# A change to a kernel

A Trainium2 kernel in raw Bass. Each change is traced through the code before it is run; then its result is given, and at the end why.

## The inputs

From the reference program:

~~~python
D_MODEL = 1024
BATCH = 1
SEQ = 256
DEPTH = 2
HEAD_DIM = 64
GROUP_WIDTH = D_MODEL // 2
GROUP_HEADS = GROUP_WIDTH // HEAD_DIM
RW_HEADS = GROUP_HEADS
RW_DIM = GROUP_WIDTH
DECAY_LORA = 64
AAA_LORA = 64
GATE_LORA = 128
RW_GN_EPS = 64e-5
MLA_HEADS = GROUP_HEADS
MLA_NOPE = HEAD_DIM
MLA_ROPE = HEAD_DIM // 2
MLA_V = HEAD_DIM
MLA_Q_RANK = D_MODEL // 4
MLA_KV_RANK = D_MODEL // 8
FOX_HEADS = GROUP_HEADS
FOX_DIM = GROUP_WIDTH
MOBA_HEADS = GROUP_HEADS
MOBA_DIM = GROUP_WIDTH
MOBA_BLOCK = 256
MOBA_TOPK = 3
MOBA_Q_CHUNK = 32
Q_BLOCK = 128
ROPE_THETA = 10000.0
NORM_EPS = 1e-6
D_FF = 256 * ((8 * D_MODEL // 3 + 255) // 256)
N_EXPERTS = 8
TOP_K = 2
D_EXPERT = 7 * D_MODEL // 2
RW_SIZES = (RW_DIM, RW_DIM, RW_DIM, DECAY_LORA, AAA_LORA, GATE_LORA)
RW_COLS = sum(RW_SIZES)
MLA_SIZES = (MLA_Q_RANK, MLA_KV_RANK, MLA_ROPE)
IN0_COLS = RW_COLS + sum(MLA_SIZES)
FOX_SIZES = (FOX_DIM, FOX_DIM, FOX_DIM, FOX_HEADS)
FOX_COLS = sum(FOX_SIZES)
D_MIX = D_MODEL
def setup_inputs(seed=0):
    out = dict(first_inputs(seed))
    for name, value in second_inputs(seed + 1).items():
        if name != "x":
            out[name + "_2"] = value
    return out
def setup_inputs(seed=0):
    import zlib
    import numpy as np
    out = dict(_drawn_inputs(seed))
    spreads = {}
    factors = {'rw_lnx_b_0': 2.743,
     'mla_qnorm_0': 2.702,
     'norm_gain_2': 4.323,
     'conv_b_2': 3.519,
     'gate_a_b_2': 35.868,
     'gate_x_b_2': 26.529}
    for name, (base, spread) in spreads.items():
        noise = np.random.default_rng([zlib.crc32(name.encode()), seed]).standard_normal(out[name].shape)
        drawn = base * np.exp(spread * noise) if base else spread * noise
        out[name] = __import__('jax').numpy.asarray(drawn.astype(out[name].dtype))
    for name, factor in factors.items():
        out[name] = (out[name] * factor).astype(out[name].dtype)
    return out
~~~

## The kernel

This version passes the check below. Parts that the changes do not touch are left out, as marked.

~~~python
from contextlib import ExitStack
import numpy as np
import concourse.bass as bass
from concourse import mybir
F32 = mybir.dt.float32
F32R = mybir.dt.float32r
BF16 = mybir.dt.bfloat16
I32 = mybir.dt.int32
ALU = mybir.AluOpType
ACT = mybir.ActivationFunctionType
AX_X = mybir.AxisListType.X
P = 128
T = 256
TT = T // P
D = 1024
DC = D // P
HD = 64
NH = 8
GW = NH * HD
GC = GW // P
E = 8
RING = 3
SLOT = 2048
SLOT_COLS = SLOT // DC
N_IN0, N_OUT, N_FFN, N_IN1 = 9, 4, 33, 12
FFN_STEPS = 11
MOE_STEPS = 14
MOE_SLOTS = 3 * MOE_STEPS
N_EARLY = N_IN0 + N_OUT + N_FFN + N_IN1 + N_OUT
N_MOE = E * MOE_SLOTS
N_IN2 = 14
N_LATE = 2 * (N_IN2 + N_OUT)
W_MOE = N_EARLY
W_LATE = N_EARLY + N_MOE
EPS = 1e-6
GN_EPS = 64e-5
NEG = -1e30
LAG = 3
NL = LAG + 2
LEVELS = (2, 4, 8, 16, 32, 64)
def rope_table(n_rot, theta, period, first=0):
    half = n_rot // 2
    inv = np.float32(theta) ** (-np.arange(0, n_rot, 2, dtype=np.float32) / np.float32(n_rot))
    ang = np.arange(T, dtype=np.float32)[None, :] * inv[:, None].astype(np.float32)
    cos, sin = np.ones((P, T), np.float32), np.zeros((P, T), np.float32)
    for f in range(P):
        if 0 <= f % period - first < n_rot:
            row = (f % period - first) % half
            cos[f], sin[f] = np.cos(ang[row]), np.sin(ang[row])
    return cos, sin
def rope_partner(n_rot, period, first=0):
    perm, half = np.zeros((P, P), np.float32), n_rot // 2
    for o in range(P):
        r = o % period - first
        if 0 <= r < half:
            perm[o + half, o] = -1.0
        elif half <= r < n_rot:
            perm[o - half, o] = 1.0
    return perm
# ... lines 60 to 73 left out
    count = ((gap >= 0) & (gap <= 128)) * 1.0 + ((gap >= 0) & (gap % 4 == 0)) + ((gap >= 0) & (gap % 16 == 0))
# ... lines 75 to 90 left out
PARAMS = dict(
# ... lines 92 to 95 left out
def program(nc, x_dram, const_dram, param_dram, w_dram, out_dram, const_at):
    ctx = ExitStack()
    with ctx:
        def sb(name, cols, dt=F32):
            return ctx.enter_context(nc.sbuf_tensor(name, [P, cols], dt))
        def sem(name):
            return ctx.enter_context(nc.semaphore(name))
        ring = sb("weight_ring", RING * SLOT)
        with nc.sbuf_tensor("rwkv_scratch", [P, 7168], F32) as scratch_b:
            pass
        whi = [sb(f"weights_high{i}", SLOT, F32R) for i in range(2)]
        wlo = [sb(f"weights_low{i}", SLOT, F32R) for i in range(2)]
        uhi_ = sb("operand_high", DC * T, F32R)
        ulo_ = sb("operand_low", DC * T, F32R)
# ... lines 110 to 112 left out
        cst = sb("constants", const_dram.shape[1])
        par = sb("parameters", param_dram.shape[1])
        tiny = sb("tiny", 192)
        zero16 = sb("zero16", P, BF16)
        passes_i = sb("expert_passes", 1, I32)
        ARENA = 15872
        with nc.sbuf_tensor("arena", [P, ARENA], F32) as arena:
            pass
        with ExitStack() as over:
            over.enter_context(nc.sbuf_tensor("arena_start", [P, ARENA - 2 * SLOT - 4 * 512], F32))
            whi.append(over.enter_context(nc.sbuf_tensor("weights_high2", [P, SLOT], F32R)))
            wlo.append(over.enter_context(nc.sbuf_tensor("weights_low2", [P, SLOT], F32R)))
            hhi = [over.enter_context(nc.sbuf_tensor(f"hidden_high{i}", [P, 512], F32R)) for i in range(2)]
            hlo = [over.enter_context(nc.sbuf_tensor(f"hidden_low{i}", [P, 512], F32R)) for i in range(2)]
        uT_ = sq_
        hT = hT_[:, :].rearrange("p (c t) -> p c t", c=DC)
        uT = sq_[:, :].rearrange("p (c t) -> p c t", c=DC)
        uhi = uhi_[:, :].rearrange("p (c t) -> p c t", c=DC)
        ulo = ulo_[:, :].rearrange("p (c t) -> p c t", c=DC)
# ... lines 132 to 135 left out
        def C(name):
            a, n = const_at[name]
            return cst[:, a:a + n]
        par_at, at = {}, 0
        for k, n in PARAMS.items():
            par_at[k] = (at, n)
            at += n
        def Pm(name):
            a, n = par_at[name]
            return par[:, a:a + n]
        def col(name, i):
            a, _ = par_at[name]
            return par[:, a + i:a + i + 1]
        class Arena:
            def __init__(self, start=0):
                self.at = start
            def take(self, n):
                a = self.at
                self.at += n
                assert self.at <= ARENA, self.at
                return arena[:, a:a + n]
        def chunks(ap, c):
            return ap.rearrange("p (c t) -> p c t", c=c)
        banks = [ctx.enter_context(nc.psum_tensor(f"bank{i}", [P, 512], F32)) for i in range(8)]
# ... lines 160 to 167 left out
        names = ("squares_ready", "std_ready", "u_half", "u_ready", "h_ready", "y_ready",
                 "zero_ready",
                 "lora_in", "kk_in", "decay_in", "exp_in", "exp_out", "keys_ready", "bonus_in",
                 "masked", "level_ct", "inv_update", "solve_x", "solve_u", "state_ready", "tok_ready",
                 "gn_in", "gn_sq", "gn_std", "gn_var", "kk_sq", "kk_std", "lru_arg",
                 "mla_sq", "mla_std", "mla_q", "mla_kv", "rope_in", "rope_done",
                 "nmax_ready", "exp_done", "rz_ready", "prob_ready",
                 "fox_z", "fox_e", "fox_d", "stick_z", "stick_l", "stick_n", "stick_arg", "stick_w",
                 "conv_done", "lru_gates", "lru_a", "lru_t", "lru_q", "lru_s", "lam_in", "lam_e", "lam_c",
                 "gate_raw", "gate_done",
                 "router_l", "router_e", "router_sel", "tok_major", "onehot", "onehot_g",
                 "moe_tab", "moe_gu", "moe_sig", "moe_hid", "moe_down", "moe_x", "moe_y", "moe_ytok",
                 "moe_gt", "moe_gtt", "moe_g", "moe_sc", "moe_add", "moe_end",
                 "act_hi", "act_lo", "moe_xh", "moe_h", "moe_tr", "moe_hh", "ffn_mid", "ffn_h", "ffn_hh", "moe_mid", "moe_act", "moe_vec", "ffn_gate", "ffn_gu", "ffn_sig", "ffn_hid", "ffn_down", "out_ready")
        S = {n: sem(n) for n in names}
        class Channel:
            def __init__(self, which, filled, freed):
                self.which, self.filled, self.freed, self.np, self.nc = which, filled, freed, 0, 0
            def claim(self, pe):
                n = self.np
                if n >= len(self.which):
                    pe.wait_ge(self.freed, n - len(self.which) + 1)
                return banks[self.which[n % len(self.which)]]
            def fill(self, ins):
                ins.then_inc(self.filled, 1)
                self.np += 1
                return self.np
            def take(self, eng):
                eng.wait_ge(self.filled, self.nc + 1)
                return banks[self.which[self.nc % len(self.which)]]
            def free(self, ins):
                ins.then_inc(self.freed, 1)
                self.nc += 1
                return self.nc
        A = Channel((0, 1, 6, 7), sem("psum_for_scalar"), sem("scalar_read_psum"))
        V = Channel((2, 3, 4, 5), sem("psum_for_vector"), sem("vector_read_psum"))
        class Step:
            def __init__(self, eng, chain):
                self.eng, self.chain, self.n, self.said = eng, chain, 0, {}
            def own(self, ins):
                self.n += 1
                ins.then_inc(self.chain, 1)
                self.eng.wait_ge(self.chain, self.n)
            def lone(self, ins):
                self.n += 1
                ins.then_inc(self.chain, 1)
            def settle(self):
                self.eng.wait_ge(self.chain, self.n)
            def say(self, ins, name):
                self.said[name] = self.said.get(name, 0) + 1
                ins.then_inc(S[name], 1)
            def wait_said(self, name):
                self.eng.wait_ge(S[name], self.said[name])
# ... lines 221 to 225 left out
        ATT = ar.at
# ... lines 227 to 249 left out
        KR = scratch_b[:, 2048:4096].rearrange("p (c a k t) -> p c a k t", c=GC, a=TT, k=2)
# ... lines 251 to 261 left out
        AT_A = arena[:, 0:14 * T]
# ... lines 263 to 268 left out
        AT = AT0.rearrange("p (h q s) -> p h q s", h=NH, q=4)
# ... lines 270 to 284 left out
        r1a, r1b = att_area[:, 0:2 * T], att_area[:, 2 * T:4 * T]
        am = Arena()
        ttok = am.take(TT * D).rearrange("p (a n) -> p a n", a=TT)
        lg = am.take(TT * E)
        big = am.take(TT * E * E)
        big2 = am.take(TT * E * E)
        rank, selm, ex, comb, posm = [am.take(TT * E) for _ in range(5)]
        cnt = am.take(E)
        table = am.take((2 * E + 1) * 4).rearrange("p (e k) -> p e k", e=2 * E + 1)
        cur = am.take(4)
        m0, den = am.take(TT), am.take(TT)
        mcnt = am.take(2)
        oh = am.take(TT * P).rearrange("p (a s) -> p a s", a=TT)
        ohg = am.take(TT * P).rearrange("p (a s) -> p a s", a=TT)
        ohgT = am.take(T)
        xg = am.take(DC * P).rearrange("p (c s) -> p c s", c=DC)
        ysl = am.take(D)
        sigb = [am.take(2 * T) for _ in range(2)]
        gtmp = [am.take(2 * T) for _ in range(2)]
        hf = [am.take(2 * T) for _ in range(2)]
        assert am.at <= ARENA - 2 * SLOT - 4 * 512
        ah = Arena()
        hq = chunks(ah.take(GC * T), GC)
        hk = chunks(ah.take(GC * T), GC)
        hv = ah.take(TT * GW).rearrange("p (a n) -> p a n", a=TT)
        hq2_ = ah.take(2 * GC * T)
        hq2 = hq2_.rearrange("p (q c t) -> p q c t", q=2, c=GC)
        gsig = chunks(hq2_, DC)
        gate = chunks(ah.take(DC * T), DC)
        bx = chunks(ah.take(2 * T), 2)
# ... lines 315 to 323 left out
        zb, zl, zw = [az.take(4 * 384).rearrange("p (h n) -> p h n", h=4) for _ in range(3)]
        assert max(ah.at, a1.at) <= ARENA - (NL + 4) * 384
        lam_t = tiny[:, 16:80]
        nmx = tiny[:, 80:96].rearrange("p (n k) -> p n k", k=2)
# ... lines 328 to 331 left out
        def slot(i):
            return ring[:, (i % RING) * SLOT:(i % RING + 1) * SLOT]
# ... lines 334 to 375 left out
        def _(pe):
            wn = [0, 0]
            def mm(out, lhsT, rhs, start=True, stop=True):
                return pe.matmul(out, lhsT, rhs, start=start, stop=stop, skip_group_check=True)
            def mm3(out, lhs, rhs, start, stop):
                mm(out, lhs[0], rhs[0], start=start, stop=False)
                mm(out, lhs[0], rhs[1], start=False, stop=False)
                return mm(out, lhs[1], rhs[0], start=False, stop=stop)
            def tr(out, in_):
                return pe.transpose(out, in_, C("ident"))
            def parts(n, bufs, inner):
                return [x[n % bufs][:, :].rearrange("p (c n) -> p c n", c=inner) for x in (whi, wlo)]
            halves = [0, 0]
            def operand_split():
                halves[0] += 2
                halves[1] += 1
                pe.wait_ge(S["act_lo"], halves[1])
            def second_half(c):
                if c == DC // 2 and halves[1] < halves[0]:
                    halves[1] += 1
                    pe.wait_ge(S["act_lo"], halves[1])
            def project(ch, late=0):
                n = wn[late]
                pe.wait_ge(split[late], n + 1)
                h, l = parts(n, 2, DC)
                bank = ch.claim(pe)[:, :].rearrange("p (j t) -> p j t", j=2)
                for j in range(2):
                    cols = slice(j * P, (j + 1) * P)
                    for c in range(DC):
                        second_half(c)
                        last = mm3(bank[:, j, :], (h[:, c, cols], l[:, c, cols]), (uhi[:, c, :], ulo[:, c, :]), c == 0, c == DC - 1)
                consumed[late, n] = (ch.filled, ch.fill(last))
                wn[late] += 1
            def project_tok(ch, late=0):
                n = wn[late]
                pe.wait_ge(split[late], n + 1)
                h, l = parts(n, 2, DC)
                bank = ch.claim(pe)[:, :].rearrange("p (a n) -> p a n", a=TT)
                for a in range(TT):
                    rows = slice(a * P, (a + 1) * P)
                    for c in range(DC):
                        second_half(c)
                        last = mm3(bank[:, a, :], (uhi[:, c, rows], ulo[:, c, rows]), (h[:, c, :], l[:, c, :]), c == 0, c == DC - 1)
                consumed[late, n] = (ch.filled, ch.fill(last))
                wn[late] += 1
            def norm(k):
                bank = A.claim(pe)
                for c in range(DC):
                    if c % 4 == 0:
                        pe.wait_ge(S["squares_ready"], 2 * k + c // 4 + 1)
                    last = mm(bank[:, 0:T], C("ones"), sq[:, c, :], start=(c == 0), stop=(c == DC - 1))
                A.fill(last)
# ... lines 428 to 448 left out
            def head_scores(q2, k):
                def go(h, bank):
                    q = q2[:, h % 2, h // 2, :]
                    mm(bank[:, 0:P], q[:, 0:P], k[:, h // 2, 0:P])
                    return mm(bank[:, P:P + T], q[:, P:T], k[:, h // 2, :])
                return go
            def rope(x, n, which):
                for c in range(0, n, 2):
                    bank = V.claim(pe)
                    V.fill(mm(bank[:, :], C(f"partner_{which}"), x[:, c:c + 2, :]))
# ... lines 459 to 494 left out
            def mla_scores(h, bank):
                mm(bank[:, 0:P], qh[:, h, 0:P], kh[:, h, 0:P])
                return mm(bank[:, P:P + T], qh[:, h, P:T], kh[:, h, :])
# ... lines 498 to 599 left out
            def out_projection(k, late=0):
                operand_split()
                for _ in range(N_OUT):
                    project(V, late)
# ... lines 604 to 624 left out
            def ffn_down(k, ahead, step):
                pe.wait_ge(split[0], ahead + (k + 1))
                h, l = parts(k, 2, 2)
                hh, hl = chunks(hhi[step % 2][:, :], 2), chunks(hlo[step % 2][:, :], 2)
                for f in range(2):
                    for c in range(DC):
                        cols = slice(c * P, (c + 1) * P)
                        last = mm3(banks[4 + c // 2][:, (c % 2) * T:(c % 2 + 1) * T], (h[:, f, cols], l[:, f, cols]),
                                   (hh[:, f, :], hl[:, f, :]), False, False)
                last.then_inc(S["ffn_down"], 1)
# ... lines 635 to 666 left out
            def fox_scores(h, bank):
                q = fq2[:, h % 2, h // 2, :]
                for lo, q0, nk in ((0, 0, P), (P, P, T)):
                    o = bank[:, lo:lo + nk]
                    mm(o, q[:, q0:q0 + P], fk[:, h // 2, 0:nk], stop=False)
                    last = mm(o, pick[:, h:h + 1].broadcast_to([P, P]), fnd[:, 0:nk], start=False)
                return last
# ... lines 674 to 686 left out
            for a in range(TT):
                for c4 in range(2):
# ... lines 689 to 691 left out
                    A.fill(last)
            pe.wait_ge(S["router_sel"], 1)
            bank = V.claim(pe)
            mm(bank[:, 0:E], C("mask4")[:, 0:P], selm[:, 0:E])
# ... lines 696 to 703 left out
            def moe_up(k, ahead, half, g):
                pe.wait_ge(split[0], ahead + (k + 1))
                h, l = parts(k, 3, DC)
                for c in range(DC):
                    last = mm3(banks[half][:, g * T:(g + 1) * T], (xhi[:, c, :], xlo[:, c, :]), (h[:, c, :], l[:, c, :]),
                               c == 0, c == DC - 1)
                if g:
                    last.then_inc(S["moe_gu"], 1)
            def moe_turn(count, half):
                pe.wait_ge(S["moe_h"], count)
                for f in range(2):
                    last = tr(banks[3][:, f * P:(f + 1) * P], hf[half][:, f * P:(f + 1) * P])
                last.then_inc(S["moe_tr"], 1)
            def moe_down(k, ahead, count, half):
                pe.wait_ge(S["moe_hid"], count)
                pe.wait_ge(split[0], ahead + (k + 1))
                h, l = parts(k, 3, 2)
                for f in range(2):
                    rows = slice(f * P, (f + 1) * P)
                    for o in range(2):
                        cols = slice(o * 512, (o + 1) * 512)
                        last = mm3(banks[4 + o][:, :], (hhi[half][:, rows], hlo[half][:, rows]), (h[:, f, cols], l[:, f, cols]),
                                   False, False)
                last.then_inc(S["moe_down"], 1)
            mm(banks[4][:, :], zero16[:, :], zero16[:, 0:1].broadcast_to([P, 512])).then_inc(S["moe_down"], 1)
            def gather(count):
                pe.wait_ge(S["onehot"], count)
                for c4 in range(2):
                    for c in range(4):
                        for a in range(TT):
                            cc = 4 * c4 + c
                            last = mm(banks[6 + c4][:, c * P:(c + 1) * P], ttok[:, a, cc * P:(cc + 1) * P], oh[:, a, :],
                                      start=(a == 0), stop=(a == 1))
                last.then_inc(S["moe_g"], 1)
            def open_outputs():
                for o in range(2):
                    mm(banks[4 + o][:, :], zero16[:, :], zero16[:, 0:1].broadcast_to([P, 512]), stop=False)
            gather(1)
            open_outputs()
            with pe.Fori(0, passes) as ps:
                with pe.Fori(0, E) as e:
                    ex_n = pe.snap(ps * E + e)
                    pe.wait_ge(S["moe_x"], ex_n + 1)
                    slots_n = pe.snap(ex_n * MOE_SLOTS)
                    steps_n = pe.snap(ex_n * MOE_STEPS)
                    k0 = N_EARLY
                    moe_up(k0, slots_n, 0, 0)
                    moe_up(k0 + 1, slots_n, 0, 1)
                    def step(k, slots_, steps_, s):
                        moe_up(k, slots_, (s + 1) % 2, 0)
                        moe_turn(steps_ + (s + 1), s % 2)
                        moe_up(k + 1, slots_, (s + 1) % 2, 1)
                        moe_down(k + 2, slots_, steps_ + (s + 1), s % 2)
                    with pe.Fori(0, (MOE_STEPS - 2) // 2) as it:
                        slots_i = pe.snap(slots_n + it * 6)
                        steps_i = pe.snap(steps_n + it * 2)
                        for s in range(2):
                            step(k0 + 2 + 3 * s, slots_i, steps_i, s)
                    s = MOE_STEPS - 2
                    step(k0 + 2 + 3 * s, slots_n, steps_n, s)
                    moe_turn(steps_n + MOE_STEPS, 1)
                    gather(ex_n + 2)
                    pe.wait_ge(S["onehot_g"], ex_n + 1)
                    for a in range(TT):
                        last = tr(banks[2][:, a * P:(a + 1) * P], ohg[:, a, :])
                    last.then_inc(S["moe_gt"], 1)
                    moe_down(k0 + MOE_SLOTS - 1, slots_n, steps_n + MOE_STEPS, 1)
                    pe.wait_ge(S["moe_ytok"], ex_n + 1)
                    for c2 in range(4):
                        bank = banks[c2]
                        for c in range(2):
                            cc = 2 * c2 + c
                            last = mm(bank[:, c * T:(c + 1) * T], ysl[:, cc * P:(cc + 1) * P], ohgT)
                        last.then_inc(S["moe_sc"], 1)
                    open_outputs()
                    pe.wait_ge(S["moe_add"], ex_n * 4 + 2)
            pe.wait_ge(S["moe_end"], 1)
            norm(4)
            for l in range(2):
                norm(5 + l)
                operand_split()
                for kind in ("q", "q", "k", "k", "v", "v", "g", "g", "x", "g", "q", "k", "v", "g"):
                    if kind == "v":
                        project_tok(A, 1)
                    else:
# ... lines 789 to 822 left out
        def _(act):
            st = Step(act, sem("scalar_step"))
            def a_(out, in_, f, **kw):
                return act.activation(out, in_, f, **kw)
            def evac(dst, width=512):
                bank = A.take(act)
                A.free(a_(dst, bank[:, 0:width], ACT.Copy))
            def hi(n, late=0):
                lands = late_landed if late else landed
                act.wait_ge(lands[n % RING], 16 * (n // RING + 1))
                if n >= 2:
                    act.wait_ge(*consumed[late, n - 2])
                a_(whi[n % 2][:, :], slot(n), ACT.Copy).then_inc(high[late], 1)
            def operand_hi(src, norm_k=None):
                for half, ready in enumerate(("u_half", "u_ready")):
                    if norm_k is not None:
                        act.wait_ge(S[ready], norm_k + 1)
                    cols = slice(half * 4 * T, (half + 1) * 4 * T)
                    st.say(a_(uhi_[:, cols], src[:, cols], ACT.Copy), "act_hi")
            def split_heads(q2):
                bank = A.take(act)
                b3 = bank[:, :].rearrange("p (c t) -> p c t", c=2)
                st.lone(a_(q2[0:HD, 0], b3[0:HD], ACT.Copy))
                A.free(a_(q2[HD:P, 1], b3[HD:P], ACT.Copy))
            def norm(k, h_done):
                if h_done:
                    act.wait_ge(S["h_ready"], h_done)
                for c4 in range(2):
                    st.say(a_(sq[:, 4 * c4:4 * c4 + 4, :], hT[:, 4 * c4:4 * c4 + 4, :], ACT.Square), "squares_ready")
                bank = A.take(act)
                A.free(a_(rstd(), bank[:, 0:T], ACT.Sqrt, scale=1.0 / D, bias=epscol))
                done["norm", k] = A.nc
            def rstd():
                return yc_[:, 0:T]
# ... lines 857 to 861 left out
            def attention(n0):
                done["attention", n0] = A.nc
                for i in range(NH + LAG):
                    if i >= LAG:
                        evac(PTs[(i - LAG) % 4], 384)
                    if i < NH:
                        n = n0 + i
                        act.wait_ge(S["nmax_ready"], n + 1)
                        st.lone(a_(Lg[i % NL][:, 0:P], Lg[i % NL][:, 0:P], ACT.Exp, bias=nmx[:, i, 0:1], accum_out=zsum[:, i, 0:1]))
                        st.say(a_(Lg[i % NL][:, P:384], Lg[i % NL][:, P:384], ACT.Exp, bias=nmx[:, i, 1:2], accum_out=zsum[:, i, 1:2]), "exp_done")
# ... lines 872 to 961 left out
            def loop_hi(k, turns, bufs):
                act.wait_ge(landed[k % RING], turns * 16 + 16 * (k // RING + 1))
                a_(whi[k % bufs][:, :], slot(k), ACT.Copy).then_inc(high[0], 1)
            w0 = N_IN0 + N_OUT
            with act.Fori(0, FFN_STEPS // 2) as it:
# ... lines 967 to 1003 left out
            for a in range(TT):
                for c4 in range(2):
                    evac(ttok[:, a, c4 * 512:(c4 + 1) * 512])
            act.wait_ge(S["router_l"], 1)
            st.say(a_(ex, ex, ACT.Exp), "router_e")
            act.wait_ge(flag_ready, 1)
            passes = act.value_load(passes_i[0:1, 0:1], min_val=1, max_val=2)
            k0 = N_EARLY
            def gathered(count):
                act.wait_ge(S["moe_g"], count)
                a_(uhi_[:, 0:512], banks[6][:, :], ACT.Copy).then_inc(S["moe_act"], 1)
                a_(uhi_[:, 512:1024], banks[7][:, :], ACT.Copy).then_inc(S["moe_xh"], 1)
            act.wait_ge(S["moe_down"], 1)
            loop_hi(k0, 0, 3)
            loop_hi(k0 + 1, 0, 3)
            gathered(1)
            with act.Fori(0, passes) as ps:
                with act.Fori(0, E) as e:
                    ex_n = act.snap(ps * E + e)
                    slots_t = act.snap(ex_n * (MOE_SLOTS // RING))
                    steps_n = act.snap(ex_n * MOE_STEPS)
                    act.wait_ge(S["moe_down"], steps_n + 1)
                    loop_hi(k0 + 2, slots_t, 3)
                    def step(k, turns, steps_, s, ahead):
                        act.wait_ge(S["moe_gu"], steps_ + (s + 1))
                        a_(sigb[s % 2][:, 0:T], banks[s % 2][:, 0:T], ACT.Sigmoid).then_inc(S["moe_sig"], 1)
                        loop_hi(k, turns, 3)
                        act.wait_ge(S["moe_down"], steps_ + (s + 1))
                        loop_hi(k + 1, turns, 3)
                        act.wait_ge(S["moe_tr"], steps_ + (s + 1))
                        a_(hhi[s % 2][:, 0:T], banks[3][:, 0:T], ACT.Copy).then_inc(S["moe_hh"], 1)
                        if ahead:
                            loop_hi(k + 2, turns, 3)
                    with act.Fori(0, (MOE_STEPS - 2) // 2) as it:
                        turns_i = act.snap(slots_t + it * 2)
                        steps_i = act.snap(steps_n + it * 2)
                        for s in range(2):
                            step(k0 + 3 + 3 * s, turns_i, steps_i, s, True)
                    step(k0 + MOE_SLOTS - 3, slots_t, steps_n, MOE_STEPS - 2, False)
                    act.wait_ge(S["moe_gu"], steps_n + MOE_STEPS)
                    a_(sigb[1][:, 0:T], banks[1][:, 0:T], ACT.Sigmoid).then_inc(S["moe_sig"], 1)
                    loop_hi(k0 + MOE_SLOTS - 1, slots_t, 3)
                    loop_hi(k0 + MOE_SLOTS, slots_t, 3)
                    act.wait_ge(S["moe_tr"], steps_n + MOE_STEPS)
                    a_(hhi[1][:, 0:T], banks[3][:, 0:T], ACT.Copy).then_inc(S["moe_hh"], 1)
                    gathered(ex_n + 2)
                    act.wait_ge(S["moe_down"], steps_n + MOE_STEPS)
                    loop_hi(k0 + MOE_SLOTS + 1, slots_t, 3)
                    act.wait_ge(S["moe_gt"], ex_n + 1)
                    a_(ohgT, banks[2][:, 0:T], ACT.Copy).then_inc(S["moe_act"], 1)
                    act.wait_ge(S["moe_down"], steps_n + (MOE_STEPS + 1))
                    a_(ysl[:, 0:512], banks[4][:, :], ACT.Copy).then_inc(S["moe_act"], 1)
                    a_(ysl[:, 512:1024], banks[5][:, :], ACT.Copy).then_inc(S["moe_ytok"], 1)
            hi(0, 1)
            hi(1, 1)
            norm(4, 4)
            for l in range(2):
                norm(5 + l, 5 + l)
                operand_hi(uT_, 5 + l)
                wl = l * (N_IN2 + N_OUT)
                for i, (dst, n) in enumerate(((hq, 0), (hq, 2), (hk, 0), (hk, 2), (hv, 0), (hv, 1), (gate, 0), (gate, 2),
                               (bx, 0), (gate, 4), (cq2, 0), (ck, 0), (cv, 0), (gate, 6))):
                    if dst is cq2:
                        split_heads(cq2)
                        hi(wl + 2 + i, 1)
                        continue
                    bank = A.take(act)
                    if dst is hv or dst is cv:
                        A.free(a_(dst[:, :, n * T:(n + 1) * T], bank[:, :].rearrange("p (a n) -> p a n", a=TT), ACT.Copy))
                    elif dst is gate:
                        st.lone(a_(gsig[:, n:n + 2, :], bank[:, :], ACT.Sigmoid))
                        A.free(a_(dst[:, n:n + 2, :], bank[:, :], ACT.Copy))
                    else:
                        A.free(a_(dst[:, n:n + 2, :], bank[:, :], ACT.Copy))
                    hi(wl + 2 + i, 1)
                st.settle()
# ... lines 1080 to 1112 left out
        def _(dve):
# ... lines 1114 to 1123 left out
            def norm(k, a_count, dst=None, name="u_ready"):
                dst = uT if dst is None else dst
                dve.wait_ge(A.freed, a_count)
                st.own(dve.reciprocal(rstd, rstd))
                for c in range(DC):
                    ins = stt(dst[:, c, :], hT[:, c, :], col("gains", k * DC + c), rstd, ALU.mult, ALU.mult)
                    if c == DC - 1:
                        st.say(ins, name)
                    elif c == DC // 2 - 1:
                        st.say(ins, "u_half")
                    else:
                        st.lone(ins)
                st.settle()
            def lo(n, late=0):
                dve.wait_ge(high[late], n + 1)
                tt(wlo[n % 2][:, :], slot(n), whi[n % 2][:, :].bitcast(F32), ALU.subtract).then_inc(split[late], 1)
            def operand_lo(src):
                for half in range(2):
                    cols = slice(half * 4 * T, (half + 1) * 4 * T)
                    dve.wait_ge(S["act_hi"], st.said.get("act_lo", 0) + 1)
                    st.say(tt(ulo_[:, cols], src[:, cols], uhi_[:, cols].bitcast(F32), ALU.subtract), "act_lo")
            def attention(n0, scale, mask, y0):
                m384 = C(mask)
                for i in range(NH + LAG + 2):
# ... lines 1148 to 1177 left out
            def clear_halves(q2):
                st.lone(dve.memset(q2[HD:P, 0], 0.0))
                st.lone(dve.memset(q2[0:HD, 1], 0.0))
            def residual(ahead, late=0):
                for n in range(N_OUT):
                    if n:
                        lo_if(ahead + n - 1, late)
                    bank = V.take(dve)
                    ins = tt(hT[:, 2 * n:2 * n + 2, :], hT[:, 2 * n:2 * n + 2, :], bank[:, :], ALU.add)
                    V.free(ins)
                dve.wait_ge(V.freed, V.nc)
                st.say(dve.memset(tiny[:, 135:136], 0.0), "h_ready")
                lo_if(ahead + N_OUT - 1, late)
            def lo_if(n, late):
                if n < (N_LATE if late else N_EARLY):
                    lo(n, late)
# ... lines 1194 to 1352 left out
            def loop_lo(k, ahead, bufs):
                dve.wait_ge(high[0], ahead + (k + 1))
                tt(wlo[k % bufs][:, :], slot(k), whi[k % bufs][:, :].bitcast(F32), ALU.subtract).then_inc(split[0], 1)
            def ffn_step(s, n):
                dve.wait_ge(S["ffn_sig"], n)
                tt(gtmp[s], sigb[s], banks[s][:, :], ALU.mult).then_inc(S["ffn_mid"], 1)
                dve.wait_ge(S["ffn_mid"], n)
                tt(hf[s], gtmp[s], banks[2 + s][:, :], ALU.mult).then_inc(S["ffn_h"], 1)
                dve.wait_ge(S["ffn_h"], n)
                cp(hhi[s][:, :], hf[s]).then_inc(S["ffn_hh"], 1)
                dve.wait_ge(S["ffn_hh"], n)
                tt(hlo[s][:, :], hf[s], hhi[s][:, :].bitcast(F32), ALU.subtract).then_inc(S["ffn_hid"], 1)
            w0 = N_IN0 + N_OUT
            with dve.Fori(0, FFN_STEPS // 2) as it:
# ... lines 1367 to 1431 left out
            st.say(ts(selm, rank, 1.5, None, ALU.is_lt), "router_sel")
            st.wait_said("router_sel")
            dve.wait_ge(S["router_e"], 1)
            st.own(tt(comb, ex, selm, ALU.mult))
            c3 = comb.rearrange("p (a e) -> p a e", a=TT)
# ... lines 1437 to 1443 left out
            dve.wait_ge(V.freed, V.nc)
            st.own(ts(rank, selm, -1e4, 1e4, ALU.mult, ALU.add))
            st.own(tt(posm, posm, rank, ALU.add))
            for a in range(TT):
                st.lone(cp(table[:, 0:E, a], posm[:, a * E:(a + 1) * E]))
                st.lone(ts(table[:, E:2 * E, a], posm[:, a * E:(a + 1) * E], -float(P), None, ALU.add))
                st.lone(cp(table[:, 0:E, 2 + a], comb[:, a * E:(a + 1) * E]))
                st.lone(cp(table[:, E:2 * E, 2 + a], comb[:, a * E:(a + 1) * E]))
            st.lone(dve.memset(table[:, 2 * E:2 * E + 1, :], -1.0))
            st.own(dve.tensor_reduce(mcnt[:, 0:1], cnt, AX_X, ALU.max))
            st.own(ts(mcnt[:, 1:2], mcnt[:, 0:1], P + 0.5, 1.0, ALU.is_gt, ALU.add))
            cp(passes_i[:, :], mcnt[:, 1:2]).then_inc(flag_ready, 1)
            dve.wait_ge(flag_ready, 1)
            passes = dve.value_load(passes_i[0:1, 0:1], min_val=1, max_val=2)
            k0 = N_EARLY
            def choose(expert, count):
                cp(cur, table[:, bass.ds(expert, 1), :].rearrange("p o k -> p (o k)")).then_inc(S["moe_tab"], 1)
                dve.wait_ge(S["moe_tab"], count)
                ts(oh[:, 0, :], C("slot_iota"), cur[:, 0:1], None, ALU.is_equal).then_inc(S["moe_vec"], 1)
                ts(oh[:, 1, :], C("slot_iota"), cur[:, 1:2], None, ALU.is_equal).then_inc(S["onehot"], 1)
            def gathered(count):
                dve.wait_ge(S["moe_xh"], count)
                tt(ulo_[:, 0:512], banks[6][:, :], uhi_[:, 0:512].bitcast(F32), ALU.subtract).then_inc(S["moe_vec"], 1)
                tt(ulo_[:, 512:1024], banks[7][:, :], uhi_[:, 512:1024].bitcast(F32), ALU.subtract).then_inc(S["moe_x"], 1)
            choose(0, 1)
            loop_lo(k0, 0, 3)
            loop_lo(k0 + 1, 0, 3)
            gathered(1)
            with dve.Fori(0, passes) as ps:
                with dve.Fori(0, E) as e:
                    ex_n = dve.snap(ps * E + e)
                    dve.wait_ge(S["onehot"], ex_n + 1)
                    ts(ohg[:, 0, :], oh[:, 0, :], cur[:, 2:3], None, ALU.mult).then_inc(S["moe_vec"], 1)
                    ts(ohg[:, 1, :], oh[:, 1, :], cur[:, 3:4], None, ALU.mult).then_inc(S["onehot_g"], 1)
                    slots_n = dve.snap(ex_n * MOE_SLOTS)
                    steps_n = dve.snap(ex_n * MOE_STEPS)
                    loop_lo(k0 + 2, slots_n, 3)
                    def hidden(steps_, s):
                        n, h = steps_ + (s + 1), s % 2
                        dve.wait_ge(S["moe_sig"], n)
                        tt(gtmp[h][:, 0:T], sigb[h][:, 0:T], banks[h][:, 0:T], ALU.mult).then_inc(S["moe_mid"], 1)
                        dve.wait_ge(S["moe_mid"], n)
                        tt(hf[h][:, 0:T], gtmp[h][:, 0:T], banks[h][:, T:2 * T], ALU.mult).then_inc(S["moe_h"], 1)
                    def hidden_low(steps_, s):
                        n, h = steps_ + (s + 1), s % 2
                        dve.wait_ge(S["moe_hh"], n)
                        tt(hlo[h][:, 0:T], banks[3][:, 0:T], hhi[h][:, 0:T].bitcast(F32), ALU.subtract).then_inc(S["moe_hid"], 1)
                    with dve.Fori(0, (MOE_STEPS - 2) // 2) as it:
                        slots_i = dve.snap(slots_n + it * 6)
                        steps_i = dve.snap(steps_n + it * 2)
                        for s in range(2):
                            hidden(steps_i, s)
                            loop_lo(k0 + 3 + 3 * s, slots_i, 3)
                            loop_lo(k0 + 4 + 3 * s, slots_i, 3)
                            hidden_low(steps_i, s)
                            loop_lo(k0 + 5 + 3 * s, slots_i, 3)
                    hidden(steps_n, MOE_STEPS - 2)
                    loop_lo(k0 + MOE_SLOTS - 3, slots_n, 3)
                    choose(ex_n + 1, ex_n + 2)
                    loop_lo(k0 + MOE_SLOTS - 2, slots_n, 3)
                    hidden_low(steps_n, MOE_STEPS - 2)
                    hidden(steps_n, MOE_STEPS - 1)
                    loop_lo(k0 + MOE_SLOTS - 1, slots_n, 3)
                    hidden_low(steps_n, MOE_STEPS - 1)
                    loop_lo(k0 + MOE_SLOTS, slots_n, 3)
                    gathered(ex_n + 2)
                    loop_lo(k0 + MOE_SLOTS + 1, slots_n, 3)
                    for c2 in range(4):
                        bank = banks[c2]
                        dve.wait_ge(S["moe_sc"], ex_n * 4 + (c2 + 1))
                        tt(hT[:, 2 * c2:2 * c2 + 2, :], hT[:, 2 * c2:2 * c2 + 2, :], bank[:, :], ALU.add).then_inc(S["moe_add"], 1)
            st.say(dve.memset(tiny[:, 160:161], 0.0), "moe_end")
            st.say(dve.memset(tiny[:, 156:157], 0.0), "h_ready")
            lo(0, 1)
            lo(1, 1)
            norm(4, done["norm", 4], dst=hT, name="u_ready")
            st.wait_said("u_ready")
            st.say(dve.memset(tiny[:, 157:158], 0.0), "h_ready")
            for l in range(2):
# ... lines 1523 to 1529 left out
                L = lambda i: lam_t[:, 2 * i:2 * i + 2]
                st.own(ts(L(2), lam, -1.0, None, ALU.mult))
                st.say(tt(L(0), L(2), lam, ALU.max), "lam_in")
                dve.wait_ge(S["lam_e"], l + 1)
                st.own(ts(L(3), L(1), 2.0, None, ALU.add))
                st.own(dve.reciprocal(L(3), L(3)))
                st.own(tt(L(3), L(3), L(1), ALU.mult))
# ... lines 1537 to 1595 left out
        def _(pool):
            st = Step(pool, sem("pool_step"))
            for n in range(5 * NH):
                i = n % NH
                pool.wait_ge(S["rz_ready"], n + 1)
                st.lone(pool.tensor_scalar(Lg[i % NL][:, 0:P], Lg[i % NL][:, 0:P], rz[:, i, 0:1], 1.0, ALU.mult, ALU.mult))
                st.say(pool.tensor_scalar(Lg[i % NL][:, P:384], Lg[i % NL][:, P:384], rz[:, i, 1:2], 1.0, ALU.mult, ALU.mult), "prob_ready")
def kernel(**inputs):
# ... lines 1604 to 1606 left out
    def feature_major(v):
        return v.reshape(-1, P).T
    def slots(m):
        return m.reshape(DC, P, -1, SLOT_COLS).transpose(2, 1, 0, 3).reshape(-1, P, SLOT)
    def down_slots(m):
        return m.reshape(-1, 2, P, D).transpose(0, 2, 1, 3).reshape(-1, P, SLOT)
    def swiglu_slots(g, u, d):
        g, u, d = slots(g), slots(u), down_slots(d)
        order = [g[0], u[0]]
        for i in range(1, len(g)):
            order += [g[i], u[i], d[i - 1]]
        return np.stack(order + [d[-1]])
# ... lines 1619 to 1628 left out
    def uq():
        m = np.pad(w["mla_wuq_0"].reshape(256, NH, 96), ((0, 0), (0, 0), (0, 32)))
        return m.reshape(2, P, NH * P).transpose(1, 0, 2).reshape(P, -1)
    def ukv():
        m = w["mla_wukv_0"].reshape(P, NH, 128)
        k = np.pad(m[:, :, :64], ((0, 0), (0, 0), (0, 64)))
        return np.concatenate([k.reshape(P, NH * P), m[:, :, 64:].reshape(P, GW)], 1)
    def block_diagonal(m):
        out = np.zeros((P, 2, 2, P), np.float32)
        for l in range(2):
            for n in range(4):
                h = n % 2
                out[h * 64:h * 64 + 64, l, n // 2, h * 64:h * 64 + 64] = m[l, n]
        return out.reshape(P, -1)
    def rows(m):
        return m.reshape(DC, P, -1).transpose(1, 0, 2).reshape(P, -1)
# ... lines 1645 to 1661 left out
    const_at, at = {}, 0
# ... lines 1663 to 1671 left out
    args = [nc.dram_tensor(k, v.shape, F32, kind="ExternalInput").ap() for k, v in arrays.items()]
    out = nc.dram_tensor("out_dram", (P, DC * T), F32, kind="ExternalOutput").ap()
# ... lines 1674 to 1678 left out
~~~

## The check

Each version is built for the chip and then run in the instruction-level simulator with its race detector on. The run must end, and the outputs must be finite and agree with the reference within bounds. A version can fail by a data race, a semaphore race, a deadlock, NaN or inf, wrong values, a read of memory that it has not written, or a refusal by the build. The simulator fills memory that was never written with NaN and refuses most reads of bytes that still belong to an earlier tile.

## Change 1, to the kernel above

~~~diff
--- before.py
+++ after.py
@@ -119,7 +119,10 @@
         with nc.sbuf_tensor("arena", [P, ARENA], F32) as arena:
             pass
         with ExitStack() as over:
-            over.enter_context(nc.sbuf_tensor("arena_start", [P, ARENA - 2 * SLOT - 4 * 512], F32))
+            over.enter_context(nc.sbuf_tensor("arena_start", [P, ARENA - 2 * SLOT - 4 * 512 - 2 * D - T], F32))
+            yhi = over.enter_context(nc.sbuf_tensor("expert_out_high", [P, D], F32R))
+            ylo = over.enter_context(nc.sbuf_tensor("expert_out_low", [P, D], F32R))
+            ohT = over.enter_context(nc.sbuf_tensor("onehot_turned", [P, T], F32R))
             whi.append(over.enter_context(nc.sbuf_tensor("weights_high2", [P, SLOT], F32R)))
             wlo.append(over.enter_context(nc.sbuf_tensor("weights_low2", [P, SLOT], F32R)))
             hhi = [over.enter_context(nc.sbuf_tensor(f"hidden_high{i}", [P, 512], F32R)) for i in range(2)]
@@ -175,7 +178,7 @@
                  "fox_z", "fox_e", "fox_d", "stick_z", "stick_l", "stick_n", "stick_arg", "stick_w",
                  "conv_done", "lru_gates", "lru_a", "lru_t", "lru_q", "lru_s", "lam_in", "lam_e", "lam_c",
                  "gate_raw", "gate_done",
-                 "router_l", "router_e", "router_sel", "tok_major", "onehot", "onehot_g",
+                 "router_l", "router_e", "router_sel", "tok_major", "onehot", "moe_yhi", "moe_ohT",
                  "moe_tab", "moe_gu", "moe_sig", "moe_hid", "moe_down", "moe_x", "moe_y", "moe_ytok",
                  "moe_gt", "moe_gtt", "moe_g", "moe_sc", "moe_add", "moe_end",
                  "act_hi", "act_lo", "moe_xh", "moe_h", "moe_tr", "moe_hh", "ffn_mid", "ffn_h", "ffn_hh", "moe_mid", "moe_act", "moe_vec", "ffn_gate", "ffn_gu", "ffn_sig", "ffn_hid", "ffn_down", "out_ready")
@@ -295,14 +298,11 @@
         m0, den = am.take(TT), am.take(TT)
         mcnt = am.take(2)
         oh = am.take(TT * P).rearrange("p (a s) -> p a s", a=TT)
-        ohg = am.take(TT * P).rearrange("p (a s) -> p a s", a=TT)
-        ohgT = am.take(T)
-        xg = am.take(DC * P).rearrange("p (c s) -> p c s", c=DC)
-        ysl = am.take(D)
+        gslot = am.take(2)
         sigb = [am.take(2 * T) for _ in range(2)]
         gtmp = [am.take(2 * T) for _ in range(2)]
         hf = [am.take(2 * T) for _ in range(2)]
-        assert am.at <= ARENA - 2 * SLOT - 4 * 512
+        assert am.at <= ARENA - 2 * SLOT - 4 * 512 - 2 * D - T
         ah = Arena()
         hq = chunks(ah.take(GC * T), GC)
         hk = chunks(ah.take(GC * T), GC)
@@ -748,6 +748,12 @@
                     steps_n = pe.snap(ex_n * MOE_STEPS)
                     k0 = N_EARLY
                     moe_up(k0, slots_n, 0, 0)
+                    pe.wait_ge(S["moe_add"], ex_n * 4 + 4)
+                    for a in range(TT):
+                        tr(banks[2][:, a * P:(a + 1) * P], oh[:, a, :])
+                    for a in range(TT):
+                        last = mm(banks[2][:, T:T + 1], oh[:, a, :], cur[:, 2 + a:3 + a], start=(a == 0), stop=(a == TT - 1))
+                    last.then_inc(S["moe_gt"], 1)
                     moe_up(k0 + 1, slots_n, 0, 1)
                     def step(k, slots_, steps_, s):
                         moe_up(k, slots_, (s + 1) % 2, 0)
@@ -763,20 +769,18 @@
                     step(k0 + 2 + 3 * s, slots_n, steps_n, s)
                     moe_turn(steps_n + MOE_STEPS, 1)
                     gather(ex_n + 2)
-                    pe.wait_ge(S["onehot_g"], ex_n + 1)
-                    for a in range(TT):
-                        last = tr(banks[2][:, a * P:(a + 1) * P], ohg[:, a, :])
-                    last.then_inc(S["moe_gt"], 1)
                     moe_down(k0 + MOE_SLOTS - 1, slots_n, steps_n + MOE_STEPS, 1)
-                    pe.wait_ge(S["moe_ytok"], ex_n + 1)
+                    pe.wait_ge(S["moe_ytok"], ex_n * 2 + 2)
+                    pe.wait_ge(S["moe_ohT"], ex_n + 1)
                     for c2 in range(4):
                         bank = banks[c2]
                         for c in range(2):
                             cc = 2 * c2 + c
-                            last = mm(bank[:, c * T:(c + 1) * T], ysl[:, cc * P:(cc + 1) * P], ohgT)
+                            mm(bank[:, c * T:(c + 1) * T], yhi[:, cc * P:(cc + 1) * P], ohT[:, :], stop=False)
+                            last = mm(bank[:, c * T:(c + 1) * T], ylo[:, cc * P:(cc + 1) * P], ohT[:, :], start=False)
                         last.then_inc(S["moe_sc"], 1)
                     open_outputs()
-                    pe.wait_ge(S["moe_add"], ex_n * 4 + 2)
+                    pe.wait_ge(S["moe_add"], ex_n * 4 + 6)
             pe.wait_ge(S["moe_end"], 1)
             norm(4)
             for l in range(2):
@@ -1024,6 +1028,9 @@
                     steps_n = act.snap(ex_n * MOE_STEPS)
                     act.wait_ge(S["moe_down"], steps_n + 1)
                     loop_hi(k0 + 2, slots_t, 3)
+                    act.wait_ge(S["moe_gt"], ex_n + 1)
+                    a_(gslot[:, 0:1], banks[2][:, T:T + 1], ACT.Copy).then_inc(S["moe_act"], 1)
+                    a_(ohT[:, :], banks[2][:, 0:T], ACT.Copy).then_inc(S["moe_ohT"], 1)
                     def step(k, turns, steps_, s, ahead):
                         act.wait_ge(S["moe_gu"], steps_ + (s + 1))
                         a_(sigb[s % 2][:, 0:T], banks[s % 2][:, 0:T], ACT.Sigmoid).then_inc(S["moe_sig"], 1)
@@ -1049,11 +1056,9 @@
                     gathered(ex_n + 2)
                     act.wait_ge(S["moe_down"], steps_n + MOE_STEPS)
                     loop_hi(k0 + MOE_SLOTS + 1, slots_t, 3)
-                    act.wait_ge(S["moe_gt"], ex_n + 1)
-                    a_(ohgT, banks[2][:, 0:T], ACT.Copy).then_inc(S["moe_act"], 1)
                     act.wait_ge(S["moe_down"], steps_n + (MOE_STEPS + 1))
-                    a_(ysl[:, 0:512], banks[4][:, :], ACT.Copy).then_inc(S["moe_act"], 1)
-                    a_(ysl[:, 512:1024], banks[5][:, :], ACT.Copy).then_inc(S["moe_ytok"], 1)
+                    for o in range(2):
+                        a_(yhi[:, o * 512:(o + 1) * 512], banks[4 + o][:, :], ACT.Copy, scale=gslot[:, 0:1]).then_inc(S["moe_yhi"], 1)
             hi(0, 1)
             hi(1, 1)
             norm(4, 4)
@@ -1456,7 +1461,9 @@
             dve.wait_ge(flag_ready, 1)
             passes = dve.value_load(passes_i[0:1, 0:1], min_val=1, max_val=2)
             k0 = N_EARLY
-            def choose(expert, count):
+            def choose(expert, count, used=None):
+                if used is not None:
+                    dve.wait_ge(S["moe_gt"], used)
                 cp(cur, table[:, bass.ds(expert, 1), :].rearrange("p o k -> p (o k)")).then_inc(S["moe_tab"], 1)
                 dve.wait_ge(S["moe_tab"], count)
                 ts(oh[:, 0, :], C("slot_iota"), cur[:, 0:1], None, ALU.is_equal).then_inc(S["moe_vec"], 1)
@@ -1465,6 +1472,7 @@
                 dve.wait_ge(S["moe_xh"], count)
                 tt(ulo_[:, 0:512], banks[6][:, :], uhi_[:, 0:512].bitcast(F32), ALU.subtract).then_inc(S["moe_vec"], 1)
                 tt(ulo_[:, 512:1024], banks[7][:, :], uhi_[:, 512:1024].bitcast(F32), ALU.subtract).then_inc(S["moe_x"], 1)
+            dve.memset(tiny[:, 161:162], 0.0).then_inc(S["moe_add"], 4)
             choose(0, 1)
             loop_lo(k0, 0, 3)
             loop_lo(k0 + 1, 0, 3)
@@ -1472,9 +1480,6 @@
             with dve.Fori(0, passes) as ps:
                 with dve.Fori(0, E) as e:
                     ex_n = dve.snap(ps * E + e)
-                    dve.wait_ge(S["onehot"], ex_n + 1)
-                    ts(ohg[:, 0, :], oh[:, 0, :], cur[:, 2:3], None, ALU.mult).then_inc(S["moe_vec"], 1)
-                    ts(ohg[:, 1, :], oh[:, 1, :], cur[:, 3:4], None, ALU.mult).then_inc(S["onehot_g"], 1)
                     slots_n = dve.snap(ex_n * MOE_SLOTS)
                     steps_n = dve.snap(ex_n * MOE_STEPS)
                     loop_lo(k0 + 2, slots_n, 3)
@@ -1499,7 +1504,7 @@
                             loop_lo(k0 + 5 + 3 * s, slots_i, 3)
                     hidden(steps_n, MOE_STEPS - 2)
                     loop_lo(k0 + MOE_SLOTS - 3, slots_n, 3)
-                    choose(ex_n + 1, ex_n + 2)
+                    choose(ex_n + 1, ex_n + 2, ex_n + 1)
                     loop_lo(k0 + MOE_SLOTS - 2, slots_n, 3)
                     hidden_low(steps_n, MOE_STEPS - 2)
                     hidden(steps_n, MOE_STEPS - 1)
@@ -1508,6 +1513,11 @@
                     loop_lo(k0 + MOE_SLOTS, slots_n, 3)
                     gathered(ex_n + 2)
                     loop_lo(k0 + MOE_SLOTS + 1, slots_n, 3)
+                    for o in range(2):
+                        cols = slice(o * 512, (o + 1) * 512)
+                        dve.wait_ge(S["moe_yhi"], ex_n * 2 + (o + 1))
+                        stt(ylo[:, cols], banks[4 + o][:, :], gslot[:, 0:1], yhi[:, cols].bitcast(F32), ALU.mult, ALU.subtract)\
+                            .then_inc(S["moe_ytok"], 1)
                     for c2 in range(4):
                         bank = banks[c2]
                         dve.wait_ge(S["moe_sc"], ex_n * 4 + (c2 + 1))
~~~

### Trace

1. Hunks in order.
   - The arena overlay gains `yhi`, `ylo` (1024 columns each) and `ohT` (256), all F32R.
   - `onehot_g` goes; `moe_yhi` and `moe_ohT` come.
   - `ohg`, `ohgT`, `xg`, `ysl` go; `gslot` (2 columns) comes.
   - PE, start of an expert: wait on `moe_add`, two transposes of `oh` into bank 2, and a gate matmul into column 256 of bank 2.
   - PE, end of an expert: the old transposes go, waits use `moe_ytok` and `moe_ohT`, the scatter uses high and low parts, and the `moe_add` target is shifted by 4.
   - ACT: copies `gslot` and `ohT` early, and scales banks 4 and 5 into `yhi` late.
   - DVE: `choose` may wait on `moe_gt`, a memset adds 4 to `moe_add`, the `ohg` products go, and `stt` writes `ylo`.

2. Does the overlay fit? The overlay start shrinks by 2*1024+256 = 2304 columns, and the three tensors take exactly 2304, so `weights_high2` and later tensors keep their addresses. `yhi` starts at column 15872-4096-2048-2304 = 7424. The `am` total is 2048+16+128+128+80+8+68+4+4+2+256+2 = 2744, plus 3072 for `sigb`, `gtmp`, `hf`, giving 5816. The assertion holds, and no named MoE temporary overlaps the new tensors.

3. Who owns those bytes outside the MoE? Later, `bx` covers columns 7168 to 7680 and crosses `yhi`. Its ACT write follows `norm(4, 4)`, which waits for `h_ready`. DVE signals that after its last add, which waited for the last `moe_sc`, issued after PE's reads of `yhi`, `ylo`, `ohT`. Earlier mixer data in this region is finished before the FFN norms and router. `sigb` and its neighbours move to 2744..5816; the FFN's first write there follows its projection, whose norm follows the mixer. These transitions are closed by the phase dependencies.

4. Is `moe_add` counted correctly? It is 4 after the memset, then gains 4 per expert. At expert 0 the top wait is 4, met by the memset. Its end wait is 0*4+6, two adds, which frees banks 0 and 1. At expert 1 the top wait is 8, all four adds of expert 0. At expert 7 the values are 32 and 34; at ex_n 15 they are 64 and 66. All increments come from DVE, so one ordered stream meets each wait. The increment of 4 is the unusual feature: the Trainium skill's key constraints speak of increments by 1 for compute, while its DMA section speaks of larger amounts for DMA. No printed builder rule decides whether a compute increment of 4 is refused; this remains a modest risk.

5. Is bank 2 safe at the top? For expert 0, DVE waited `V.freed` before the memset, so earlier Vector reads of bank 2 are over. For expert 1, threshold 8 includes the third add, which read bank 2. PE then writes columns 0:256 and 256:257. ACT reads only after `moe_gt` = ex_n+1. The next writer is scatter `c2` = 2, behind `moe_ohT` = ex_n+1. The `ohT` copy follows the `gslot` copy on ACT's FIFO, with datapath work in order. The steps between use banks 0, 1, 3, 4, 5, 6, 7. No second engine meets PE in bank 2.

6. Does the gate matmul's start flag damage the transposes? The Trainium skill's PSUM page says `first_mm` clears written bits, not data. Columns 0:256 keep the transpose, and column 256 is overwritten by a = 0, then accumulated by a = 1. Output partition s is the sum over tokens of `oh[t,a,s] * cur[t,2+a]`, which is the gate of slot s. Both operands are F32 with K=128, M=128, N=1. An empty slot gets zero.

7. Can `cur` or `oh` be read before it is written, or replaced too soon? PE passed `gather(ex_n+1)`, waiting for `onehot` ex_n+1; that signal follows the `moe_tab` wait and the write of `cur`. The next `choose` waits for `moe_gt` ex_n+1, attached to PE's last gate matmul, after the gather and transposes. Expert 0 replaces them only after count 1; expert 7 after count 8. The removed `onehot` wait served only the removed products.

8. Does ACT read a stale `gslot` as its scale? The copy carries only `moe_act`, and ACT has no direct wait on it. Between copy and use, ACT issues `hhi` copies with `moe_hh`; DVE waits for these before `moe_hid`, PE waits for `moe_hid` before the final `moe_down`, and ACT waits for steps_n+15. The signal from the later ACT copy carries the earlier one through ACT's strict FIFO. DVE's read is behind `moe_yhi`, from a still later instruction. The next `gslot` write is behind a `moe_gt` that follows all DVE adds, hence after `stt`.

9. Output banks. ACT scales bank 4 (`moe_yhi` odd), then bank 5. DVE waits ex_n*2+1 before bank 4 and ex_n*2+2 before bank 5, so ACT and DVE are in different banks. PE waits `moe_ytok` ex_n*2+2: 2, 4, ..., 16 in the first pass. Only afterwards does `open_outputs` rewrite banks 4 and 5. `yhi` of the next expert is written after another `moe_down`, later on PE than the scatter.

10. Operand legality and values. `stt` has one PSUM input, one SBUF input and a `[P, 1]` scalar, giving y*g - `yhi`. Its argument order agrees with the norm use. ACT takes a per-partition SBUF scale; the Trainium skill permits pointer scales, though special operand handling for Copy leaves a small doubt. The scatter has both operands F32R; `ohT` is exact 0 or 1. `stop=False` then `start=False` sums high and low. For c = 1 the start flag clears bits after c = 0 has finished, leaving data intact. The result is the gated output per token, as before.

11. Can the waits form a cycle? At expert 1's top, PE needs split k0, produced by DVE before expert 0's adds, and `moe_add` 8, which needs no new PE work beyond expert 0's scatter. ACT waits for `moe_gt` only after high k0+2 is issued. At the end, DVE awaits `moe_yhi`; ACT first supplies high k0+43, which DVE's `loop_lo` consumes, then waits for PE's last `moe_down`. PE has its `moe_hid` and split from DVE lines earlier than `gathered`. The graph advances.

12. Remaining details: `tiny` column 161 lies within 192. The semaphore list grows by one, against the 256 on the core, of which some are reserved. `choose` reaches table index 16 at most, within 17 rows.

13. The riskiest new access is bank 2 at an expert's top, closed by `moe_add` ex_n*4+4 before PE and by `moe_gt` and `moe_ohT` around ACT. The `gslot` scale read is closed by the `moe_hh`, `moe_hid`, `moe_down` chain. Residual risk sits in the increment of 4 and the pointer scale on Copy. The forecast is a pass.

Verdict before the run: it passes the check (chance of passing: 80 in 100).

### Result

The version passed the check. It also gave the right result on a Trainium2 chip.

## Why change 1 passed

A near version failed with a data race:

~~~text
PsumBankConflict: PSUM bank conflict (core 0): PE WRITE(bank2) and the earlier DVE READ(bank2) both use PSUM bank 2, partitions 0-31, and nothing orders them: the earlier instruction is DVE instruction #631 and engine PE is only synchronized with DVE instructions through #630.
Prior Instruction I-7856 : DVE TensorTensor wait:S[moe_sc]>=R[DVE_tmp_7853] out=[dt.float32@hT_set+1024:[[2048, 128], [1, 512]]] in=[dt.float32@hT_set+1024:[[2048, 128], [1, 512]], dt.float32@bank2_set:[[512, 128], [1, 512]]] op=AluOpType.add  update:S[moe_add]++1
[cut]
~~~

From that version to this one:

~~~diff
--- before.py
+++ after.py
@@ -749,4 +749,5 @@
                     k0 = N_EARLY
                     moe_up(k0, slots_n, 0, 0)
+                    pe.wait_ge(S["moe_add"], ex_n * 4 + 4)
                     for a in range(TT):
                         tr(banks[2][:, a * P:(a + 1) * P], oh[:, a, :])
@@ -780,5 +781,5 @@
                         last.then_inc(S["moe_sc"], 1)
                     open_outputs()
-                    pe.wait_ge(S["moe_add"], ex_n * 4 + 2)
+                    pe.wait_ge(S["moe_add"], ex_n * 4 + 6)
             pe.wait_ge(S["moe_end"], 1)
             norm(4)
@@ -1472,4 +1473,5 @@
                 tt(ulo_[:, 0:512], banks[6][:, :], uhi_[:, 0:512].bitcast(F32), ALU.subtract).then_inc(S["moe_vec"], 1)
                 tt(ulo_[:, 512:1024], banks[7][:, :], uhi_[:, 512:1024].bitcast(F32), ALU.subtract).then_inc(S["moe_x"], 1)
+            dve.memset(tiny[:, 161:162], 0.0).then_inc(S["moe_add"], 4)
             choose(0, 1)
             loop_lo(k0, 0, 3)
~~~

The weak place is bank 2 at the top of an expert. The change moves `tr(banks[2][:, a * P:(a + 1) * P], oh[:, a, :])` there, just after the previous expert's scatter, whose third result DVE still has to add from bank 2.

In the near version PE had waited only for `ex_n * 4 + 2`, which is two adds, those of banks 0 and 1. The message shows this: the unordered read is DVE #631, the bank 2 add with `update:S[moe_add]++1`, while PE is synchronized through #630. The first `moe_up` writes bank 0 and adds no wait on DVE's add of bank 2.

The line that holds is `pe.wait_ge(S["moe_add"], ex_n * 4 + 4)`. The memset puts 4 on the semaphore before the first expert. Expert 0 passes at 4, and expert 1 waits for 8, which includes all four adds of expert 0. The closing wait moves with the offset to `ex_n * 4 + 6`, still two adds of the current expert. Without the memset, expert 0 would wait for 4 on a semaphore at 0, while DVE's adds need PE to go on (not run).

The deciding rule is the message's: two engines on one bank and the same partitions must be ordered. The Trainium skill's PSUM page agrees, by bank and quadrant.

The trace in hindsight. The forecast was right. Step 5 decided it: "threshold 8 includes the third add, which read bank 2", exactly the read in the near version's message. Step 4's values recount correctly: 4 and 6 for expert 0, 8 for expert 1's top, 32 and 34 for expert 7, 64 and 66 for `ex_n` 15. The column sums 2744, 5816 and 7424 also hold. The result settles two doubts, in the simulator and on the chip: the compute increment of 4 and the pointer scale on `ACT.Copy` are both accepted. Step 3's account of the FFN and the earlier mixer rested partly on left-out lines.

To carry over. When a PSUM write moves from the end of a loop body to its start, check that the writer's last wait covers the previous trip's read of that very bank. If a wait is offset to cover this, check that the first trip starts with the offset already on the semaphore and that every other wait on it has moved too.
